# A change to a kernel

A Trainium2 kernel in Tile. Each change is traced through the code before it is run; then its result is given, and at the end why.

## The inputs

From the reference program:

~~~python
D_MODEL = 2048
BATCH = 1
SEQ = 256
DEPTH = 1
GRID_W = 64
CTX_LEN = 256
N_HEADS_ATTN = 16
HEAD_DIM = 64
D_ATTN = N_HEADS_ATTN * HEAD_DIM
D_MIX = D_MODEL
D_CONV = D_MIX - D_ATTN
N_CONV_GROUPS = 16
CONV_WIDTH = 3
WIN_H = 8
WIN_W = 16
ROW_BLOCK = 2
D_FF = 5632
ROPE_BASE = 10000.0
EPS = 1e-6
N_MOD = 9
SPLITS = (D_ATTN, 2 * D_ATTN, 3 * D_ATTN, 3 * D_ATTN + D_CONV, 3 * D_ATTN + 2 * D_CONV)
D_IN = 3 * D_ATTN + 3 * D_CONV
kernel_name = "hybrid_na_shortconv_macaron_dit_layer"
_drawn_inputs = setup_inputs
def setup_inputs(seed: int = 0) -> dict:
    key = jax.random.key(seed)
    ks = jax.random.split(key, 24)
    f32 = jnp.float32
    L, D = DEPTH, D_MODEL
    def nrm(k, shape, s):
        return jax.random.normal(k, shape, f32) * s
    def gain(k, shape):
        return 1.0 + 0.05 * jax.random.normal(k, shape, f32)
    return {
        "x": nrm(ks[0], (BATCH, SEQ, D), 1.0),
        "c": nrm(ks[1], (BATCH, D), 1.0),
        "ctx": nrm(ks[2], (BATCH, CTX_LEN, D), 1.0),
        "c_ctx": nrm(ks[3], (D,), 1.0),
        "w_ada": nrm(ks[4], (L, D, N_MOD * D), 0.5 * D ** -0.5),
        "b_ada": nrm(ks[5], (L, N_MOD * D), 0.02),
        "ff1_norm": gain(ks[6], (L, D)),
        "ff1_w_in": nrm(ks[7], (L, D, 2 * D_FF), D ** -0.5),
        "ff1_w_out": nrm(ks[8], (L, D_FF, D), D_FF ** -0.5),
        "mix_norm": gain(ks[9], (L, D)),
        "w_in": nrm(ks[10], (L, D, D_IN), D ** -0.5),
        "q_norm": gain(ks[11], (L, HEAD_DIM)),
        "k_norm": gain(ks[12], (L, HEAD_DIM)),
        "rpb": nrm(ks[13], (L, N_HEADS_ATTN, 2 * WIN_H - 1, 2 * WIN_W - 1), 0.1),
        "conv_w": nrm(ks[14], (L, CONV_WIDTH, D_CONV), CONV_WIDTH ** -0.5),
        "conv_b": nrm(ks[15], (L, D_CONV), 0.02),
        "out_norm_attn": gain(ks[16], (L, D_ATTN)),
        "out_norm_conv": gain(ks[17], (L, D_CONV)),
        "w_out": nrm(ks[18], (L, D_MIX, D), D_MIX ** -0.5),
        "ff2_norm": gain(ks[19], (L, D)),
        "ff2_w_in": nrm(ks[20], (L, D, 2 * D_FF), D ** -0.5),
        "ff2_w_out": nrm(ks[21], (L, D_FF, D), D_FF ** -0.5),
    }
def setup_inputs(seed=0):
    import zlib
    import numpy as np
    out = dict(_drawn_inputs(seed))
    spreads = {}
    factors = {'ff1_norm': 7.116,
     'mix_norm': 2.911,
     'q_norm': 8.0,
     'k_norm': 8.0,
     'rpb': 40.716,
     'conv_b': 64.0,
     'out_norm_attn': 25.79,
     'out_norm_conv': 25.75,
     'ff2_norm': 8.0}
    for name, (base, spread) in spreads.items():
        noise = np.random.default_rng([zlib.crc32(name.encode()), seed]).standard_normal(out[name].shape)
        drawn = base * np.exp(spread * noise) if base else spread * noise
        out[name] = __import__('jax').numpy.asarray(drawn.astype(out[name].dtype))
    for name, factor in factors.items():
        out[name] = (out[name] * factor).astype(out[name].dtype)
    return out
~~~

## The kernel

This version passes the check below.

~~~python
from collections import deque
from contextlib import ExitStack
import numpy as np
import concourse.bacc as bacc
import concourse.bass as bass
import concourse.tile as tile
from concourse import mybir
from concourse.bass_utils import run_bass_kernel_spmd
F32 = mybir.dt.float32
F32R = mybir.dt.float32r
BF16 = mybir.dt.bfloat16
AF = mybir.ActivationFunctionType
ALU = mybir.AluOpType
P = 128
D = 2048
KT = D // P
S = 256
L = 256
T = S + L
DFF = 5632
NF = DFF // P
CH = 4
NCH = NF // CH
H = 16
HD = 64
DA = 1024
GW = 64
WIN_H, WIN_W = 8, 16
EPS = 1e-6
RB = 2 * WIN_W - 1
BIG = 1.0e30
LEAD = 8
NU = 2
N_PE = 4
N1, N2 = 1, 3
QKV = (0, 2, 4, 3, 1, 5)
D1, D2, D3 = 5.0, 3.0, 5.0
C_FF1, C_MIX, C_FF2, C_ON, C_CW, C_CB, C_BADA = 0, 16, 32, 48, 64, 88, 96
N_PRM = 96 + 9 * KT
class Weights:
    def __init__(self, nc, pool, ahead_dma=3, ahead_split=2):
        self.nc, self.pool = nc, pool
        self.ad, self.asp = ahead_dma, ahead_split
        self.todo = deque()
        self.loaded = deque()
        self.ready = deque()
    def plan(self, aps, whole=False):
        self.todo.extend((ap, whole) for ap in aps)
    def _load(self):
        ap, whole = self.todo.popleft()
        n = ap.shape[-1]
        raw = self.pool.tile([P, 1024], F32, tag="wraw", bufs=4, name="wraw")
        self.nc.sync.dma_start(out=raw[:, :n], in_=ap)
        self.loaded.append((raw, n, whole))
    def _split(self):
        raw, n, whole = self.loaded.popleft()
        if whole:
            self.ready.append((None, None, raw))
            return
        hi = self.pool.tile([P, 1024], F32R, tag="whi", bufs=3, name="whi")
        lo = self.pool.tile([P, 1024], F32R, tag="wlo", bufs=3, name="wlo")
        self.nc.scalar.copy(out=hi[:, :n], in_=raw[:, :n])
        self.nc.vector.tensor_sub(lo[:, :n], raw[:, :n], hi[:, :n].bitcast(F32))
        self.ready.append((hi, lo, raw))
    def next(self):
        while self.todo and len(self.loaded) + len(self.ready) < self.ad + 1:
            self._load()
        while self.loaded and len(self.ready) < self.asp + 1:
            self._split()
            if self.todo:
                self._load()
        return self.ready.popleft()
def build(nc, tc, ctx, I, out):
    dve, act, pe, pool = nc.vector, nc.scalar, nc.tensor, nc.gpsimd
    ctx.enter_context(tc.manual_schedule(engines={mybir.EngineType.PE}))
    cp = ctx.enter_context(tc.tile_pool(name="const", bufs=1))
    xp = ctx.enter_context(tc.tile_pool(name="state", bufs=1))
    wp = ctx.enter_context(tc.tile_pool(name="weights", bufs=4))
    npl = ctx.enter_context(tc.tile_pool(name="norm", bufs=1))
    ps = ctx.enter_context(tc.tile_pool(name="psum", bufs=8, space=bass.MemoryType.PSUM))
    def bank(name):
        return ps.tile([P, 512], F32, tag="bank", bufs=8, name=name)
    def work(name, n=T):
        return npl.tile([P, T], F32, tag="work", bufs=4, name=name)[:, :n]
    clock = [0.0]
    side = []
    def go(gen, after=0.0):
        side.append([clock[0] + after, gen])
    def tick(us):
        clock[0] += us
        for e in list(side):
            if e[0] <= clock[0]:
                d = next(e[1], None)
                if d is None:
                    side.remove(e)
                else:
                    e[0] = clock[0] + d
    def flush():
        while side:
            e = min(side, key=lambda e: e[0])
            d = next(e[1], None)
            if d is None:
                side.remove(e)
            else:
                e[0] += d
    cT = cp.tile([P, KT, 2], F32, name="cT")
    nc.sync.dma_start(out=cT, in_=I["cT"])
    xg = [xp.tile([P, 4, T], F32, tag=f"x{g}", name=f"x{g}") for g in range(4)]
    X = [xg[k // 4][:, k % 4, :] for k in range(KT)]
    for g in range(4):
        nc.sync.dma_start(out=xg[g], in_=I["x"][:, 4 * g : 4 * g + 4, :])
    prm = cp.tile([P, N_PRM], F32, name="prm")
    nc.sync.dma_start(out=prm, in_=I["prm"])
    ident = cp.tile([P, P], F32, name="ident")
    nc.sync.dma_start(out=ident, in_=I["ident"])
    sel = cp.tile([P, 2], F32, name="sel")
    nc.sync.dma_start(out=sel, in_=I["sel"])
    ones = cp.tile([P, P], F32, name="ones")
    dve.memset(ones, 1.0)
    nhalf = cp.tile([P, 32], F32, name="nhalf")
    dve.memset(nhalf, -0.5)
    sc = cp.tile([P, 2 * KT + 30], F32, name="sc")
    dve.memset(sc[:, 2 * KT :], 0.0)
    act.activation(sc[:, : 2 * KT], cT.rearrange("p k v -> p (k v)"), AF.Silu)
    def cvec(kk):
        return sc[:, 2 * kk : 2 * kk + 32]
    def pcol(c):
        return prm[:, c : c + 1]
    def bada(s, dt):
        return pcol(C_BADA + s * KT + dt)
    mods = cp.tile([P, 9, KT, 2], F32, name="mods")
    pool.memset(mods, 0.0)
    gsc = cp.tile([P, 3, KT, 2], F32, name="gsc")
    hgate = cp.tile([P, 2, KT, 2], F32, name="hgate")
    half = cp.tile([P, 2], F32, name="half")
    b1 = cp.tile([P, KT], F32, name="b1")
    dve.tensor_scalar(out=b1, in0=prm[:, C_BADA + KT : C_BADA + 2 * KT], scalar1=1.0, scalar2=None, op0=ALU.add)
    W = Weights(nc, wp)
    def split_tiles(k):
        hh = xp.tile([P, T], F32R, tag=f"hhi{k}", name=f"hhi{k}")
        hl = xp.tile([P, T], F32R, tag=f"hlo{k}", name=f"hlo{k}")
        return hh, hl
    def mm3(o, w, x, first, last):
        (wh, wl), (xh, xl) = w, x
        pe.matmul(o, lhsT=wh, rhs=xh, start=first, stop=False, skip_group_check=True)
        pe.matmul(o, lhsT=wh, rhs=xl, start=False, stop=False, skip_group_check=True)
        pe.matmul(o, lhsT=wl, rhs=xh, start=False, stop=last, skip_group_check=True)
    def rsqrt_cols(src, n, inv):
        v, w, y, t, r = (npl.tile([P, 32], F32, tag=f"rs_{c}", bufs=2 if c == "r" else 1, name=f"rs_{c}")[:, :n] for c in "vwytr")
        dve.tensor_scalar(out=v, in0=src, scalar1=inv, scalar2=EPS, op0=ALU.mult, op1=ALU.add)
        pool.tensor_tensor(out=y, in0=v, in1=nhalf[:, :n], op=ALU.pow)
        dve.tensor_scalar(out=w, in0=v, scalar1=-0.5, scalar2=None, op0=ALU.mult)
        dve.tensor_mul(t, y, y)
        dve.tensor_mul(t, t, w)
        dve.scalar_tensor_tensor(out=r, in0=t, scalar=1.5, in1=y, op0=ALU.add, op1=ALU.mult)
        return r
    def col_sums(st, c0, sq, nt, first, last):
        for j in range(nt):
            pe.matmul(st[:, c0 + j : c0 + j + 1], lhsT=sq[:, j * P : (j + 1) * P], rhs=ones[:, 0:1],
                      start=(first and j == 0), stop=last, skip_group_check=True)
    class Stat:
        def __init__(self, n, feats, name, acc=None):
            self.n, self.feats, self.name, self.seen = n, feats, name, 0
            self.acc = npl.tile([P, T], F32, tag="accsq", bufs=1, name=name + "_acc")[:, :n] if acc is None else acc
        def add(self, src, early=False):
            n = self.n
            self.seen += 1
            if self.seen == 1:
                act.activation(self.acc, src, AF.Square)
                return
            if early:
                self.sq = work(self.name + "_sq", n)
            else:
                self.sq = npl.tile([P, T], F32, tag="sq", bufs=2, name=self.name + "_sq")
            act.activation(self.sq[:, :n], src, AF.Square)
            self.whole = early
            if early or self.seen < self.feats // P:
                dve.tensor_add(self.acc, self.acc, self.sq[:, :n])
        def sums(self):
            nt = self.n // P
            self.st = bank("stat")
            col_sums(self.st, 0, self.acc, nt, True, self.whole)
            if not self.whole:
                col_sums(self.st, 0, self.sq, nt, False, True)
        def spread(self):
            n, nt = self.n, self.n // P
            self.r = r = rsqrt_cols(self.st[:, :nt], nt, 1.0 / self.feats)
            dg = npl.tile([P, T], F32, tag="sq", bufs=2, name="diag")
            for j in range(nt):
                q = dg[:, j * P : (j + 1) * P]
                if j % 2:
                    act.activation(q, ident, AF.Copy, scale=r[:, j : j + 1])
                else:
                    dve.tensor_scalar(out=q, in0=ident, scalar1=r[:, j : j + 1], scalar2=None, op0=ALU.mult)
            self.now = bank("spread")[:, :n]
            pe.matmul(self.now, lhsT=ones, rhs=dg[:, :n], start=True, stop=True)
            self.R = npl.tile([P, T], F32, tag="R", bufs=1, name=self.name + "_R")[:, :n]
            act.copy(out=self.R, in_=self.now)
        def finish(self):
            self.sums()
            self.spread()
        def rows(self):
            o, self.now = self.now if self.now is not None else self.R, None
            return o
    def make_h(k, stat, n, sec_shift, T_):
        hh, hl = split_tiles(k)
        t = work("h_raw", T_)
        R = stat.rows()
        for v in range(T_ // S):
            sl = slice(v * S, (v + 1) * S)
            dve.tensor_mul(t[:, sl], X[k][:, sl], R[:, sl])
            dve.tensor_scalar(out=t[:, sl], in0=t[:, sl], scalar1=gsc[:, n, k, v : v + 1],
                              scalar2=mods[:, sec_shift, k, v : v + 1], op0=ALU.mult, op1=ALU.add)
            act.copy(out=hh[:, sl], in_=t[:, sl])
            dve.tensor_sub(hl[:, sl], t[:, sl], hh[:, sl].bitcast(F32))
        return hh, hl
    def make_u(k, n, uhi, ulo):
        t = work("u_raw", S)
        dve.tensor_scalar(out=t, in0=X[k][:, :S], scalar1=gsc[:, n, k, 0:1], scalar2=None, op0=ALU.mult)
        act.copy(out=uhi[:, k, :], in_=t)
        dve.tensor_sub(ulo[:, k, :], t, uhi[:, k, :].bitcast(F32))
    def shift_products(o, sec, k, w, first, last):
        g = k % 4
        v = mods[:, sec : sec + 2].rearrange("p s k v -> p (s k v)")[:, 2 * k : 2 * k + 32]
        pe.matmul(o[32 * g : 32 * g + 32, :], lhsT=v, rhs=w, start=first, stop=last, tile_position=(0, 32 * g),
                  skip_group_check=True)
    def ada_jobs():
        two = [(s, dt) for s in (2, 3, 4) for dt in range(KT)]
        one = [(s, dt) for s in (5, 6, 7, 8) for dt in range(KT)]
        order = two[N_PE:KT] + [j for i in range(2 * KT) for j in (two[KT + i], one[2 * i], one[2 * i + 1])]
        for s, dt in order:
            for h in range(2):
                yield (s, dt, h)
    jobs = ada_jobs()
    turn = [0]
    def ada_step(ada_t, junk, cb):
        j = next(jobs, None)
        if j is None:
            return False
        s, dt, h = j
        nv = 2 if s < 5 else 1
        a = ada_t[turn[0] % len(ada_t)]
        turn[0] += 1
        nc.sync.dma_start(out=a, in_=I["w_ada_t"][s - 2, dt, :, h * 1024 : (h + 1) * 1024])
        for v in range(nv):
            m, acc = mods[:, s, dt, v : v + 1], half[:, v : v + 1]
            dve.tensor_tensor_reduce(out=junk, in0=a, in1=cb[:, v, h * 1024 : (h + 1) * 1024], scale=1.0,
                                     scalar=acc if h else bada(s, dt), op0=ALU.mult, op1=ALU.add,
                                     accum_out=m if h else acc)
        if h == 1:
            if s in (2, 8):
                dve.tensor_scalar(out=hgate[:, 0 if s == 2 else 1, dt, :nv], in0=mods[:, s, dt, :nv], scalar1=0.5,
                                  scalar2=None, op0=ALU.mult)
            if s in (4, 7):
                n = 1 if s == 4 else 2
                dve.tensor_scalar(out=gsc[:, n, dt, :nv], in0=mods[:, s, dt, :nv], scalar1=1.0,
                                  scalar2=pcol((C_MIX if n == 1 else C_FF2) + dt), op0=ALU.add, op1=ALU.mult)
        return True
    def gate_project(dt):
        pa = bank("ada")
        for j in range(2):
            a = W.next()[2].rearrange("p (k c) -> p k c", c=P)
            for i in range(8):
                g = i % 4
                pe.matmul(pa[32 * g : 32 * g + 32, :P], lhsT=cvec(8 * j + i), rhs=a[:, i, :],
                          start=(j == 0 and i < 4), stop=(j == 1 and i >= 4), tile_position=(0, 32 * g),
                          skip_group_check=True)
        am = work("am", P)
        act.copy(out=am, in_=pa[:, :P])
        yield 2.0
        pm = pa[:, P : P + 2]
        pe.matmul(pm, lhsT=am, rhs=sel, start=True, stop=True)
        dve.tensor_scalar(out=hgate[:, 0, dt, :], in0=pm, scalar1=bada(2, dt), scalar2=0.5, op0=ALU.add, op1=ALU.mult)
    def ff_gate(pl, pa, pb, T_, R=None, sw=None):
        sa, gr = work("sa", T_), work("gr", T_)
        if R is None:
            act.activation(sa, pa[:, :T_], AF.Silu)
            dve.tensor_mul(gr, sa, pb[:, :T_])
        else:
            dve.tensor_mul(sa, pa[:, :T_], R)
            act.activation(sa, sa, AF.Silu, bias=sw[:, 0:1])
            dve.tensor_mul(gr, pb[:, :T_], R)
            dve.scalar_tensor_tensor(out=gr, in0=gr, scalar=sw[:, 2:3], in1=sa, op0=ALU.add, op1=ALU.mult)
        gh = pl.tile([P, T], F32R, tag="ghi", bufs=LEAD, name="ghi")
        gl = pl.tile([P, T], F32R, tag="glo", bufs=LEAD, name="glo")
        act.copy(out=gh[:, :T_], in_=gr)
        dve.tensor_sub(gl[:, :T_], gr, gh[:, :T_].bitcast(F32))
        return gh, gl
    def ff_order(done):
        order = [("in", f) for f in range(done, LEAD)]
        if done == CH:
            for dt in range(N_PE):
                order.insert(2 * dt + 1 if dt < 3 else len(order), ("gate", dt))
        for c in range(NCH):
            order.append(("out", c))
            order += [("in", f) for f in range(LEAD + c * CH, min(LEAD + (c + 1) * CH, NF))]
        return order
    def ff_plan(win, wout, done):
        for what, i in ff_order(done):
            if what == "in":
                W.plan([win(2 * i + ab, hf) for ab in range(2) for hf in range(2)])
            elif what == "gate":
                W.plan([I["w_ada_g"][i, j] for j in range(2)], whole=True)
            else:
                W.plan([wout[dp, i] for dp in range(KT // 2)])
    def ff(pl, hs, T_, n, done, background, finish, G=None):
        G = G if G is not None else {}
        us = 24 * (T_ * 0.4167 + 2) / 1e3
        for what, i in ff_order(done):
            if what == "in":
                banks = []
                for ab in range(2):
                    o = bank("ff_ab")
                    for hf in range(2):
                        wh, wl, _ = W.next()
                        for j in range(8):
                            k = hf * 8 + j
                            cs = slice(j * P, (j + 1) * P)
                            mm3(o[:, :T_], (wh[:, cs], wl[:, cs]), [t[:, :T_] for t in hs[k]], k == 0, k == KT - 1)
                        background()
                        tick(us)
                    banks.append(o)
                G[i] = ff_gate(pl, banks[0], banks[1], T_)
            elif what == "gate":
                gen = gate_project(i)
                go(gen, next(gen))
            else:
                for dp in range(KT // 2):
                    wh, wl, _ = W.next()
                    os_ = [bank("ff_o"), bank("ff_o")]
                    for fs in (range(CH - 1), (CH - 1,)):
                        for d in range(2):
                            for j in fs:
                                cs = slice((d * CH + j) * P, (d * CH + j + 1) * P)
                                mm3(os_[d][:, :T_], (wh[:, cs], wl[:, cs]), [t[:, :T_] for t in G[i * CH + j]],
                                    j == 0, j == CH - 1)
                    background()
                    for d in range(2):
                        k = 2 * dp + d
                        for v in range(T_ // S):
                            sl = slice(v * S, (v + 1) * S)
                            dve.scalar_tensor_tensor(out=X[k][:, sl], in0=os_[d][:, sl],
                                                     scalar=hgate[:, n, k, v : v + 1], in1=X[k][:, sl],
                                                     op0=ALU.mult, op1=ALU.add)
                        if i == NCH - 1:
                            finish(k)
                    tick(us)
                for j in range(CH):
                    del G[i * CH + j]
    W.plan([I["ff1_w0"][k] for k in range(KT)])
    ff_plan(lambda b, hf: I["ff1_w1"][b - 2 * CH, hf], I["ff1_w2"], CH)
    W.plan([I["w_qkv"][g, j] for g in QKV for j in range(8)])
    W.plan([I["w_bcu"][i, hf] for ch in range(8) for i in (8 + ch, 16 + ch, ch) for hf in range(2)])
    W.plan([I["w_out"][d, hf] for dg in (range(8), range(8, 16)) for hf in range(2) for d in dg])
    ff_plan(lambda b, hf: I["ff2_w1"][b, hf], I["ff2_w2"], 0)
    with ExitStack() as e1:
        fp = e1.enter_context(tc.tile_pool(name="ff1", bufs=1))
        cb = fp.tile([P, 2 * D], F32, tag="area0", name="cb")
        area = fp.tile([P, 2 * D], F32, tag="area1", name="area")
        part = area[:, : 3 * T].rearrange("p (b t) -> p b t", t=T)
        ada_t = [area[:, 3 * T + 1024 * i : 3 * T + 1024 * (i + 1)] for i in range(2)]
        junk = area[:, 3 * T + 2048 :].bitcast(BF16)
        hs = []
        with ExitStack() as e0:
            sp = e0.enter_context(tc.tile_pool(name="start", bufs=2))
            def ada_load(dt):
                t = []
                for j in range(4):
                    a = sp.tile([P, 4, 2 * P], F32, tag="a0", bufs=8, name="a0")
                    nc.sync.dma_start(out=a, in_=I["w_ada_n"][dt, :, 4 * j : 4 * j + 4, :])
                    t.append(a)
                return t
            def ada_project(tiles, kk):
                pa = bank("ada")
                for j in range(4):
                    a = tiles[j]
                    for g in range(4):
                        pe.matmul(pa[32 * g : 32 * g + 32, : 2 * P], lhsT=cvec(4 * j + g), rhs=a[:, g, :],
                                  start=(j == 0), stop=(j == 3), tile_position=(0, 32 * g), skip_group_check=True)
                am = ada_t[kk % 2][:, : 2 * P]
                act.copy(out=am, in_=pa[:, : 2 * P])
                return pa, am
            def ada_columns(dt, pa, am):
                pm = pa[:, 2 * P : 2 * P + 4]
                for s in range(2):
                    pe.matmul(pm[:, 2 * s : 2 * s + 2], lhsT=am[:, s * P : (s + 1) * P], rhs=sel, start=True, stop=True)
                dve.tensor_scalar(out=mods[:, 0, dt, :], in0=pm[:, 0:2], scalar1=bada(0, dt), scalar2=None, op0=ALU.add)
                dve.tensor_scalar(out=gsc[:, 0, dt, :], in0=pm[:, 2:4], scalar1=b1[:, dt : dt + 1],
                                  scalar2=pcol(C_FF1 + dt), op0=ALU.add, op1=ALU.mult)
            stat = Stat(T, D, "s1")
            for k in range(KT):
                stat.add(X[k], early=True)
            W.ad = W.asp = 1
            tiles = ada_load(0)
            stat.sums()
            nxt = ada_project(tiles, 0)
            stat.spread()
            ada_columns(0, *nxt)
            hs.append(make_h(0, stat, 0, 0, T))
            acc = [None] * 8
            for k in range(KT):
                tiles = ada_load(k + 1) if k + 1 < KT else None
                wh, wl, _ = W.next()
                for n, b in enumerate((5, 0, 6, 1, 7, 2, 3, 4)):
                    if n == N1 and tiles:
                        nxt = ada_project(tiles, k + 1)
                    if n == N2 and tiles:
                        ada_columns(k + 1, *nxt)
                        hs.append(make_h(k + 1, stat, 0, 0, T))
                    cs = slice(b * P, (b + 1) * P)
                    if b < 5:
                        if k == 0:
                            acc[b] = bank("ff_ab")
                        mm3(acc[b], (wh[:, cs], wl[:, cs]), hs[k], k == 0, k == KT - 1)
                    else:
                        o = bank("ff_p")
                        mm3(o, (wh[:, cs], wl[:, cs]), hs[k], True, True)
                        acc[b] = part[:, b - 5, :]
                        if k == 0:
                            act.copy(out=acc[b], in_=o)
                        else:
                            dve.tensor_add(acc[b], acc[b], o)
            W.ad, W.asp = 3, 2
            nc.sync.dma_start(out=cb, in_=I["crow"].to_broadcast([P, 2 * D]))
            act.activation(cb, cb, AF.Silu)
            cb = cb.rearrange("p (v d) -> p v d", v=2)
        with ExitStack() as e0:
            gp = e0.enter_context(tc.tile_pool(name="ff1g", bufs=1))
            G = {f: ff_gate(gp, acc[2 * f], acc[2 * f + 1], T) for f in range(CH)}
            count = [0]
            def background():
                count[0] += 1
                ada_step(ada_t, junk, cb)
                if count[0] <= 16:
                    ada_step(ada_t, junk, cb)
            stat = Stat(T, D, "s2")
            u = []
            def finish(k):
                if not u:
                    while ada_step(ada_t, junk, cb):
                        pass
                    u.append(fp.tile([P, KT, S], F32R, tag="area0", name="uhi"))
                    u.append(fp.tile([P, KT, S], F32R, tag="area1", name="ulo"))
                stat.add(X[k])
                make_u(k, 1, *u)
            ff(gp, hs, T, 0, CH, background, finish, G)
        qo = [bank("qkv") for _ in range(2)]
        sp_ = bank("shift")
        raws = []
        for j in range(8):
            wh, wl, wr = W.next()
            raws.append(wr)
            for kk in range(2):
                k = 2 * j + kk
                cs = slice(kk * 512, (kk + 1) * 512)
                for tb in range(2):
                    x2 = [t[:, k, tb * P : (tb + 1) * P] for t in u]
                    mm3(qo[tb], x2, (wh[:, cs], wl[:, cs]), k == 0, k == KT - 1)
            if j % 2:
                for i in range(4):
                    k = 2 * j - 2 + i
                    shift_products(sp_, 3, k, raws[j - 1 + i // 2][:, i % 2 * 512 : i % 2 * 512 + 512], k < 4, k >= 12)
            if j == 1:
                stat.sums()
            if j == 3:
                stat.spread()
        am = work("am")
        act.copy(out=am, in_=sp_)
        sw = bank("shiftb")
        pe.matmul(sw, lhsT=sel[:, 0:1].to_broadcast([P, P]), rhs=am, start=True, stop=True)
        swb = npl.tile([P, T], F32, tag="sq", bufs=2, name="swb")
        act.copy(out=swb, in_=sw)
        q0 = [work("qk_raw") for _ in range(2)]
        for tb in range(2):
            dve.scalar_tensor_tensor(out=q0[tb], in0=qo[tb], scalar=stat.r[:, tb : tb + 1], in1=swb,
                                     op0=ALU.mult, op1=ALU.add)
    with ExitStack() as e2:
        mp = e2.enter_context(tc.tile_pool(name="mix", bufs=1))
        hs = [None] * KT
        rope = mp.tile([P, 2, 2, HD], F32, tag="qk_res", bufs=2, name="rope")
        nc.sync.dma_start(out=rope, in_=I["rope"])
        qkn = mp.tile([P, 2, 2, HD], F32, name="qkn")
        nc.sync.dma_start(out=qkn.rearrange("p a b c -> p (a b c)"), in_=I["qkn"].to_broadcast([P, 4 * HD]))
        mask = mp.tile([P, 1, GW], F32, name="mask")
        nc.sync.dma_start(out=mask[:, 0, :], in_=I["mask"])
        tab = mp.tile([P, 2, 2, 2, HD], F32, name="tab")
        qT = mp.tile([P, H // 2, S], F32, name="qT")
        kT = mp.tile([P, H // 2, T], F32, tag="kT", name="kT")
        vt = mp.tile([P, T // P, DA], F32, tag="vt", name="vt")
        aT = [X[k][:, S:] for k in range(8)]
        yT = [X[8 + k][:, S:] for k in range(8)]
        NB = [mp.tile([P, T], F32, tag=f"nb{i}", name=f"nb{i}") for i in range(2)]
        for t in NB:
            pool.memset(t[:, S:], 0.0)
        def head_group(which, g, os_, done=False):
            n = len(os_)
            raws = os_
            if not done:
                raws = [work("qk_raw") for _ in os_]
                for raw, o in zip(raws, os_):
                    act.copy(out=raw, in_=o)
            ss = npl.tile([P, 32], F32, tag="qk_ss", bufs=2, name="qk_ss")
            for tb, raw in enumerate(raws):
                sq = npl.tile([P, T], F32, tag="sq", bufs=2, name="qk_sq")
                act.activation(sq, raw, AF.Square)
                dve.tensor_reduce(out=ss[:, 8 * tb : 8 * tb + 8], in_=sq.rearrange("p (h d) -> p h d", d=HD),
                                  axis=mybir.AxisListType.X, op=ALU.add)
            yield D1
            r = rsqrt_cols(ss[:, : 8 * n], 8 * n, 1.0 / HD)
            yield D2
            for tb, raw in enumerate(raws):
                r3 = raw.rearrange("p (h d) -> p h d", d=HD)
                dve.tensor_mul(r3, r3, r[:, 8 * tb : 8 * tb + 8].unsqueeze(2).to_broadcast([P, 8, HD]))
                res = mp.tile([P, 512], F32, tag="qk_res", bufs=2, name="qk_res")
                res3 = res.rearrange("p (h d) -> p h d", d=HD)
                if tb < 2:
                    t2 = npl.tile([P, T], F32, tag="sq", bufs=2, name="qk_t2")
                    dve.tensor_mul(res3, r3, tab[:, which, tb, 0:1, :].to_broadcast([P, 8, HD]))
                    r5 = raw.rearrange("p (h z s i) -> p h z s i", z=2, s=2, i=16)
                    t5 = t2.rearrange("p (h z s i) -> p h z s i", z=2, s=2, i=16)
                    sn = tab[:, which, tb, 1:2, :].rearrange("p o (z s i) -> p o z s i", z=2, s=2)
                    for s in range(2):
                        dve.tensor_mul(t5[:, :, :, s, :], r5[:, :, :, 1 - s, :],
                                       sn[:, :, :, s, :].to_broadcast([P, 8, 2, 16]))
                    dve.tensor_add(res, res, t2)
                else:
                    dve.tensor_mul(res3, r3, qkn[:, 1, 0:1, :].to_broadcast([P, 8, HD]))
                yield D3
                pt = bank("qk_t")
                for j in range(4):
                    pe.transpose(pt[:, j * P : (j + 1) * P], res[:, j * P : (j + 1) * P], ident)
                dst = qT if which == 0 else kT
                act.copy(out=dst[:, 4 * g : 4 * g + 4, tb * P : (tb + 1) * P],
                         in_=pt.rearrange("p (j t) -> p j t", t=P))
        def qkv_group(g):
            which, gg = g // 2, g % 2
            tbs = 2 if which == 0 else 4
            o = [bank("qkv") for _ in range(tbs)]
            for j in range(8):
                wh, wl, _ = W.next()
                for kk in range(2):
                    k = 2 * j + kk
                    if hs[k] is None:
                        hs[k] = make_h(k, stat, 1, 3, T)
                    cs = slice(kk * 512, (kk + 1) * 512)
                    for tb in range(tbs):
                        xh, xl = (t[:, tb * P : (tb + 1) * P] for t in hs[k])
                        mm3(o[tb], (xh, xl), (wh[:, cs], wl[:, cs]), k == 0, k == KT - 1)
                tick(tbs * 1.3)
            if which == 2:
                for tb in range(tbs):
                    act.copy(out=vt[:, tb, gg * 512 : (gg + 1) * 512], in_=o[tb])
            else:
                gen = head_group(which, gg, o)
                go(gen, next(gen))
        acc2 = npl.tile([P, T], F32, tag="accsq", bufs=1, name="mix_acc")
        stat_a, stat_c = Stat(S, DA, "sa", acc2[:, :S]), Stat(S, DA, "sc", acc2[:, S:])
        def attn_unit(pr, qb):
            nbs = []
            for h in range(2):
                hd = 2 * pr + h
                bs = mp.tile([P, 4, GW], F32, tag="bias", bufs=2, name="bias")
                rpb = I["rpb"]
                for r in range(2):
                    src = bass.AP(tensor=rpb.tensor,
                                  offset=(hd * (2 * WIN_H - 1) + WIN_H - 1 - (2 * qb + r)) * GW * RB + WIN_W - 1,
                                  ap=[[RB - 1, GW], [GW * RB, 4], [1, GW]])
                    nc.sync.dma_start(out=bs[r * GW : (r + 1) * GW], in_=src)
                nbs.append(bs)
            yield 2.0
            for h in range(2):
                pool.tensor_sub(NB[h][:, :S].rearrange("p (r w) -> p r w", w=GW), mask.to_broadcast([P, 4, GW]),
                                nbs[h])
            yield 2.0
            so = [bank("score"), bank("score")]
            for h in range(2):
                pe.matmul(so[h], lhsT=qT[64 * h : 64 * h + 64, pr, qb * P : (qb + 1) * P],
                          rhs=kT[64 * h : 64 * h + 64, pr, :], start=True, stop=True)
            pbs = []
            ms = mp.tile([P, 2], F32, tag="mx", bufs=2, name="mx")
            sm = mp.tile([P, 2], F32, tag="sm", bufs=2, name="sm")
            rs = mp.tile([P, 2], F32, tag="rs", bufs=2, name="rs")
            for h in range(2):
                pb = mp.tile([P, T], F32, tag="prob", bufs=3, name="prob")
                dve.tensor_tensor_reduce(out=pb, in0=so[h], in1=NB[h], scale=1.0, scalar=3.0e38, op0=ALU.add,
                                         op1=ALU.min, accum_out=ms[:, h : h + 1])
                act.activation(pb, pb, AF.Exp, bias=ms[:, h : h + 1], scale=-1.0, accum_out=sm[:, h : h + 1])
                pbs.append(pb)
            yield 2.0
            dve.reciprocal(out=rs, in_=sm)
            for h in range(2):
                dve.tensor_scalar(out=pbs[h], in0=pbs[h], scalar1=rs[:, h : h + 1], scalar2=None, op0=ALU.mult)
            yield 2.0
            PT = []
            for h in range(2):
                pt = bank("pt")
                for j in range(4):
                    pe.transpose(pt[:, j * P : (j + 1) * P], pbs[h][:, j * P : (j + 1) * P], ident)
                t = mp.tile([P, 4, P], F32, tag="pt", bufs=3, name="ptT")
                act.copy(out=t, in_=pt.rearrange("p (j t) -> p j t", t=P))
                PT.append(t)
            yield 2.0
            o = bank("av")
            for j in range(4):
                for h in range(2):
                    hd = 2 * pr + h
                    pe.matmul(o[64 * h : 64 * h + 64, :P], lhsT=vt[:, j, hd * HD : (hd + 1) * HD], rhs=PT[h][:, j, :],
                              start=(j == 0), stop=(j == 3), tile_position=(0, 64 * h), skip_group_check=True)
            a = aT[pr][:, qb * P : (qb + 1) * P]
            act.copy(out=a, in_=o[:, :P])
            if qb == 1:
                stat_a.add(aT[pr])
        def conv_tail(ch, c_, u_, b_):
            us = work("us", S)
            act.copy(out=us, in_=u_[:, :S])
            z = work("z", S + 2)
            pool.memset(z[:, 0:1], 0.0)
            pool.memset(z[:, S + 1 : S + 2], 0.0)
            dve.tensor_mul(z[:, 1 : S + 1], us, c_[:, :S])
            y = yT[ch]
            dve.tensor_scalar(out=y, in0=z[:, 0:S], scalar1=pcol(C_CW + ch), scalar2=pcol(C_CB + ch),
                              op0=ALU.mult, op1=ALU.add)
            for j in (1, 2):
                dve.scalar_tensor_tensor(out=y, in0=z[:, j : j + S], scalar=pcol(C_CW + 8 * j + ch), in1=y,
                                         op0=ALU.mult, op1=ALU.add)
            dve.tensor_mul(y, y, b_[:, :S])
            stat_c.add(y)
        def conv(ch):
            banks = []
            for i in range(3):
                o = bank("bcu")
                for hf in range(2):
                    wh, wl, _ = W.next()
                    for j in range(8):
                        k = hf * 8 + j
                        cs = slice(j * P, (j + 1) * P)
                        mm3(o[:, :S], (wh[:, cs], wl[:, cs]), [t[:, :S] for t in hs[k]], k == 0, k == KT - 1)
                    tick(2.6)
                banks.append(o)
            conv_tail(ch, *banks)
        ys = [None] * KT
        def out_norm(first, stat, src):
            stat.sums()
            yield 1.0
            stat.spread()
            yield 2.0
            for k in range(8):
                hh, hl = split_tiles(first + k)
                dve.scalar_tensor_tensor(out=src[k], in0=src[k], scalar=pcol(C_ON + first + k), in1=stat.rows(),
                                         op0=ALU.mult, op1=ALU.mult)
                act.copy(out=hh[:, :S], in_=src[k])
                dve.tensor_sub(hl[:, :S], src[k], hh[:, :S].bitcast(F32))
                ys[first + k] = (hh, hl)
                if k % 2:
                    yield 0.5
        for w in range(2):
            for tb in range(2):
                for c in range(2):
                    dve.scalar_tensor_tensor(out=tab[:, w, tb, c, :], in0=rope[:, tb, c, :],
                                             scalar=(-(HD ** -0.5) if w == 0 else 1.0), in1=qkn[:, w, c, :],
                                             op0=ALU.mult, op1=ALU.mult)
        gen = head_group(0, 0, q0, True)
        go(gen, next(gen))
        for g in QKV[1:3]:
            qkv_group(g)
        for u in range(8):
            go(attn_unit(u // 2, u % 2), 4.0 + 12.0 * u)
        for g in QKV[3:]:
            qkv_group(g)
        units = []
        for u in range(8, 16):
            units.append(attn_unit(u // 2, u % 2))
            go(units[-1], 8.0 + 10.0 * (u - 8))
        for ch in range(8):
            conv(ch)
            if ch == 6:
                while any(e[1] in units for e in side):
                    tick(1.0)
                go(out_norm(0, stat_a, aT))
        while side:
            tick(1.0)
        assert ys[7] is not None
        go(out_norm(8, stat_c, yT))
        assert len(side) == 1
        stat = Stat(S, D, "s3")
        for dg in (range(8), range(8, 16)):
            ob = [bank("wo") for _ in range(4)]
            for hf in range(2):
                for d in dg:
                    o = ob[d % 4][:, S * (d // 4 % 2) : S * (d // 4 % 2) + S]
                    wh, wl, _ = W.next()
                    for j in range(8):
                        k = hf * 8 + j
                        cs = slice(j * P, (j + 1) * P)
                        mm3(o, (wh[:, cs], wl[:, cs]), [t[:, :S] for t in ys[k]],
                            k == 0 and d // 4 % 2 == 0, k == KT - 1)
                    tick(2.6)
                    if hf == 1:
                        dve.scalar_tensor_tensor(out=X[d][:, :S], in0=o, scalar=mods[:, 5, d, 0:1],
                                                 in1=X[d][:, :S], op0=ALU.mult, op1=ALU.add)
                        stat.add(X[d][:, :S])
                        if d == 0:
                            u = [mp.tile([P, KT, S], F32R, tag=t, name=t) for t in ("vt", "kT")]
                        make_u(d, 2, *u)
        fo = [bank("ff_ab") for _ in range(2 * NU)]
        sp_ = bank("shift")
        for b in range(2 * NU):
            for hf in range(2):
                wh, wl, wr = W.next()
                for j in range(8):
                    k = hf * 8 + j
                    cs = slice(j * P, (j + 1) * P)
                    mm3(fo[b][:, :S], (wh[:, cs], wl[:, cs]), [t[:, k, :] for t in u], k == 0, k == KT - 1)
                for j in range(8):
                    k = hf * 8 + j
                    shift_products(sp_[:, b * P : (b + 1) * P], 6, k, wr[:, j * P : (j + 1) * P], k < 4, k >= 12)
                if (b, hf) == (0, 0):
                    stat.sums()
                if (b, hf) == (1, 0):
                    stat.spread()
                    hs = [make_h(k, stat, 2, 6, S) for k in range(KT)]
        am = work("am")
        act.copy(out=am, in_=sp_)
        sw = bank("shiftt")
        for b in range(2 * NU):
            pe.matmul(sw[:, 2 * b : 2 * b + 2], lhsT=am[:, b * P : (b + 1) * P], rhs=sel, start=True, stop=True)
        swc = cp.tile([P, 4 * NU], F32, name="swc")
        dve.tensor_copy(out=swc, in_=sw[:, : 4 * NU])
    with ExitStack() as e3:
        gp = e3.enter_context(tc.tile_pool(name="ff2", bufs=1))
        G = {f: ff_gate(gp, fo[2 * f], fo[2 * f + 1], S, stat.R, swc[:, 4 * f :]) for f in range(NU)}
        def finish2(k):
            nc.sync.dma_start(out=out[:, k, :], in_=X[k][:, :S])
        ff(gp, hs, S, 1, NU, lambda: None, finish2, G)
def _consts():
    ident = np.eye(P, dtype=np.float32)
    sel = np.zeros((P, 2), np.float32)
    for g in range(4):
        for v in range(2):
            sel[32 * g + v, v] = 1.0
    pos = np.arange(S)
    nf = HD // 4
    inv = (np.float32(10000.0) ** (-np.arange(nf, dtype=np.float32) / np.float32(nf))).astype(np.float32)
    rope = np.zeros((S, 2, HD), np.float32)
    for z, ps in enumerate((pos // GW, pos % GW)):
        ang = ps.astype(np.float32)[:, None] * inv[None, :]
        cos, sin = np.cos(ang).astype(np.float32), np.sin(ang).astype(np.float32)
        o = z * 2 * nf
        rope[:, 0, o : o + nf] = cos
        rope[:, 0, o + nf : o + 2 * nf] = cos
        rope[:, 1, o : o + nf] = -sin
        rope[:, 1, o + nf : o + 2 * nf] = sin
    rope = np.ascontiguousarray(rope.reshape(2, P, 2, HD).transpose(1, 0, 2, 3))
    w = np.arange(GW)
    start = np.clip(w - WIN_W // 2, 0, GW - WIN_W)
    m = np.full((GW, GW), BIG, np.float32)
    for q in range(GW):
        m[q, start[q] : start[q] + WIN_W] = 0.0
    mask = np.ascontiguousarray(np.tile(m, (2, 1)))
    return ident, sel, rope, mask
def _arrays(x, c, ctx, c_ctx, w_ada, b_ada, ff1_norm, ff1_w_in, ff1_w_out, mix_norm, w_in, q_norm, k_norm, rpb,
            conv_w, conv_b, out_norm_attn, out_norm_conv, w_out, ff2_norm, ff2_w_in, ff2_w_out):
    cc = np.ascontiguousarray
    def cols(v):
        return np.asarray(v).reshape(-1, P).T
    def dmaj(v):
        return np.asarray(v)[0].T.reshape(KT, P, -1).transpose(1, 0, 2)
    A = {}
    A["x"] = cc(np.concatenate([dmaj(x), dmaj(ctx)], axis=2))
    c2 = np.stack([np.asarray(c)[0], np.asarray(c_ctx)])
    A["cT"] = cc(c2.reshape(2, KT, P).transpose(2, 1, 0))
    A["crow"] = cc(c2.reshape(1, 2 * D))
    A["prm"] = cc(np.concatenate([cols(v) for v in (ff1_norm, mix_norm, ff2_norm, out_norm_attn, out_norm_conv, conv_w,
                                                    conv_b, b_ada)], axis=1))
    wa = np.asarray(w_ada)[0].reshape(D, 9, KT, P)
    A["w_ada_n"] = cc(wa[:, :2].reshape(KT, P, 2, KT, P).transpose(3, 1, 0, 2, 4).reshape(KT, P, KT, 2 * P))
    A["w_ada_g"] = cc(wa[:, 2, :N_PE].reshape(2, 8, P, N_PE, P).transpose(3, 0, 2, 1, 4).reshape(N_PE, 2, P, 1024))
    A["w_ada_t"] = cc(wa[:, 2:].transpose(1, 2, 3, 0))
    A["ident"], A["sel"], A["rope"], A["mask"] = _consts()
    qn, kn = np.asarray(q_norm)[0], np.asarray(k_norm)[0]
    sw = [(i // 32) * 32 + (i + 16) % 32 for i in range(HD)]
    A["qkn"] = cc(np.stack([qn, qn[sw], kn, kn[sw]]).reshape(1, 4 * HD))
    A["rpb"] = cc(np.broadcast_to(np.asarray(rpb).reshape(-1, 1, RB), (H * (2 * WIN_H - 1), GW, RB)).reshape(-1))
    def ff_in(w):
        v = np.asarray(w)[0].reshape(2, 8, P, 2, NF, P)
        return v.transpose(4, 3, 0, 2, 1, 5).reshape(2 * NF, 2, P, 1024)
    def ff_out(w):
        v = np.asarray(w)[0].reshape(NCH, CH, P, KT // 2, 2, P)
        return cc(v.transpose(3, 0, 2, 4, 1, 5).reshape(KT // 2, NCH, P, 1024))
    w0 = np.asarray(ff1_w_in)[0].reshape(KT, P, 2, NF, P)[:, :, :, :CH]
    A["ff1_w0"] = cc(w0.transpose(0, 1, 3, 2, 4).reshape(KT, P, 2 * CH * P))
    A["ff1_w1"] = cc(ff_in(ff1_w_in)[2 * CH :])
    A["ff1_w2"] = ff_out(ff1_w_out)
    A["ff2_w1"] = cc(ff_in(ff2_w_in))
    A["ff2_w2"] = ff_out(ff2_w_out)
    wi = np.asarray(w_in)[0]
    A["w_qkv"] = cc(wi[:, : 3 * DA].reshape(8, 2, P, 6, 512).transpose(3, 0, 2, 1, 4).reshape(6, 8, P, 1024))
    A["w_bcu"] = cc(wi[:, 3 * DA :].reshape(2, 8, P, 24, P).transpose(3, 0, 2, 1, 4).reshape(24, 2, P, 1024))
    A["w_out"] = cc(np.asarray(w_out)[0].reshape(2, 8, P, KT, P).transpose(3, 0, 2, 1, 4).reshape(KT, 2, P, 1024))
    return A
def kernel(**inputs):
    arrays = _arrays(**{k: np.asarray(v) for k, v in inputs.items()})
    nc = bacc.Bacc("TRN2", target_bir_lowering=False, num_devices=1, dynamic_dma_scratch_size=1024)
    I = {k: nc.dram_tensor(k, a.shape, mybir.dt.from_np(a.dtype), kind="ExternalInput").ap() for k, a in arrays.items()}
    out = nc.dram_tensor("out_0_dram", (P, KT, S), F32, kind="ExternalOutput").ap()
    with tile.TileContext(nc) as tc, ExitStack() as ctx:
        build(nc, tc, ctx, I, out)
    r = run_bass_kernel_spmd(nc, [arrays], core_ids=[0])
    o = np.asarray(r.results[0]["out_0_dram"])
    return np.ascontiguousarray(o.transpose(2, 1, 0).reshape(1, S, D))
~~~

## The check

Each version is built for the chip and then run in the instruction-level simulator with its race detector on. The run must end, and the outputs must be finite and agree with the reference within bounds. A version can fail by a data race, a semaphore race, a deadlock, NaN or inf, wrong values, a read of memory that it has not written, or a refusal by the build. The simulator fills memory that was never written with NaN and refuses most reads of bytes that still belong to an earlier tile. Tile gives a tile its slot at its first write; tiles of one tag take their slots in the order in which the code first writes them, while other ready work may be reordered; a deadlock over slots is found when the kernel is built.

## Change 1, to the kernel above

~~~diff
--- before.py
+++ after.py
@@ -35,6 +35,7 @@
 N1, N2 = 1, 3
 QKV = (0, 2, 4, 3, 1, 5)
 D1, D2, D3 = 5.0, 3.0, 5.0
+HPJ, HPB = 1, 2
 C_FF1, C_MIX, C_FF2, C_ON, C_CW, C_CB, C_BADA = 0, 16, 32, 48, 64, 88, 96
 N_PRM = 96 + 9 * KT
 class Weights:
@@ -202,15 +203,21 @@
         def rows(self):
             o, self.now = self.now if self.now is not None else self.R, None
             return o
-    def make_h(k, stat, n, sec_shift, T_):
+    def make_h(k, stat, n, sec_shift, T_, split=False, on_act=False):
         hh, hl = split_tiles(k)
         t = work("h_raw", T_)
         R = stat.rows()
-        for v in range(T_ // S):
-            sl = slice(v * S, (v + 1) * S)
+        step = S if split else T_
+        for c in range(0, T_, step):
+            sl = slice(c, c + step)
             dve.tensor_mul(t[:, sl], X[k][:, sl], R[:, sl])
-            dve.tensor_scalar(out=t[:, sl], in0=t[:, sl], scalar1=gsc[:, n, k, v : v + 1],
-                              scalar2=mods[:, sec_shift, k, v : v + 1], op0=ALU.mult, op1=ALU.add)
+            for v in range(c // S, (c + step) // S):
+                s2 = slice(v * S, (v + 1) * S)
+                g, a = gsc[:, n, k, v : v + 1], mods[:, sec_shift, k, v : v + 1]
+                if on_act and v == T_ // S - 1:
+                    act.activation(t[:, s2], t[:, s2], AF.Identity, bias=a, scale=g)
+                else:
+                    dve.tensor_scalar(out=t[:, s2], in0=t[:, s2], scalar1=g, scalar2=a, op0=ALU.mult, op1=ALU.add)
             act.copy(out=hh[:, sl], in_=t[:, sl])
             dve.tensor_sub(hl[:, sl], t[:, sl], hh[:, sl].bitcast(F32))
         return hh, hl
@@ -396,7 +403,7 @@
             nxt = ada_project(tiles, 0)
             stat.spread()
             ada_columns(0, *nxt)
-            hs.append(make_h(0, stat, 0, 0, T))
+            hs.append(make_h(0, stat, 0, 0, T, split=True))
             acc = [None] * 8
             for k in range(KT):
                 tiles = ada_load(k + 1) if k + 1 < KT else None
@@ -406,7 +413,7 @@
                         nxt = ada_project(tiles, k + 1)
                     if n == N2 and tiles:
                         ada_columns(k + 1, *nxt)
-                        hs.append(make_h(k + 1, stat, 0, 0, T))
+                        hs.append(make_h(k + 1, stat, 0, 0, T, split=True))
                     cs = slice(b * P, (b + 1) * P)
                     if b < 5:
                         if k == 0:
@@ -444,6 +451,7 @@
                 stat.add(X[k])
                 make_u(k, 1, *u)
             ff(gp, hs, T, 0, CH, background, finish, G)
+        hs = []
         qo = [bank("qkv") for _ in range(2)]
         sp_ = bank("shift")
         raws = []
@@ -464,19 +472,24 @@
                 stat.sums()
             if j == 3:
                 stat.spread()
-        am = work("am")
-        act.copy(out=am, in_=sp_)
-        sw = bank("shiftb")
-        pe.matmul(sw, lhsT=sel[:, 0:1].to_broadcast([P, P]), rhs=am, start=True, stop=True)
-        swb = npl.tile([P, T], F32, tag="sq", bufs=2, name="swb")
-        act.copy(out=swb, in_=sw)
-        q0 = [work("qk_raw") for _ in range(2)]
-        for tb in range(2):
-            dve.scalar_tensor_tensor(out=q0[tb], in0=qo[tb], scalar=stat.r[:, tb : tb + 1], in1=swb,
-                                     op0=ALU.mult, op1=ALU.add)
+            if j >= 4:
+                hs += [make_h(len(hs) + i, stat, 1, 3, T, on_act=True) for i in range(HPJ)]
+        def first_queries():
+            am = work("am")
+            act.copy(out=am, in_=sp_)
+            yield 1.0
+            sw = bank("shiftb")
+            pe.matmul(sw, lhsT=sel[:, 0:1].to_broadcast([P, P]), rhs=am, start=True, stop=True)
+            swb = npl.tile([P, T], F32, tag="sq", bufs=2, name="swb")
+            act.copy(out=swb, in_=sw)
+            raws = [work("qk_raw") for _ in range(2)]
+            for tb in range(2):
+                dve.scalar_tensor_tensor(out=raws[tb], in0=qo[tb], scalar=stat.r[:, tb : tb + 1], in1=swb,
+                                         op0=ALU.mult, op1=ALU.add)
+            yield from head_group(0, 0, raws, True)
     with ExitStack() as e2:
         mp = e2.enter_context(tc.tile_pool(name="mix", bufs=1))
-        hs = [None] * KT
+        hs += [None] * (KT - len(hs))
         rope = mp.tile([P, 2, 2, HD], F32, tag="qk_res", bufs=2, name="rope")
         nc.sync.dma_start(out=rope, in_=I["rope"])
         qkn = mp.tile([P, 2, 2, HD], F32, name="qkn")
@@ -541,7 +554,7 @@
                 for kk in range(2):
                     k = 2 * j + kk
                     if hs[k] is None:
-                        hs[k] = make_h(k, stat, 1, 3, T)
+                        hs[k] = make_h(k, stat, 1, 3, T, on_act=True)
                     cs = slice(kk * 512, (kk + 1) * 512)
                     for tb in range(tbs):
                         xh, xl = (t[:, tb * P : (tb + 1) * P] for t in hs[k])
@@ -659,7 +672,7 @@
                     dve.scalar_tensor_tensor(out=tab[:, w, tb, c, :], in0=rope[:, tb, c, :],
                                              scalar=(-(HD ** -0.5) if w == 0 else 1.0), in1=qkn[:, w, c, :],
                                              op0=ALU.mult, op1=ALU.mult)
-        gen = head_group(0, 0, q0, True)
+        gen = first_queries()
         go(gen, next(gen))
         for g in QKV[1:3]:
             qkv_group(g)
@@ -718,7 +731,9 @@
                     stat.sums()
                 if (b, hf) == (1, 0):
                     stat.spread()
-                    hs = [make_h(k, stat, 2, 6, S) for k in range(KT)]
+                    hs = []
+                if b >= 1:
+                    hs += [make_h(len(hs) + i, stat, 2, 6, S, on_act=True) for i in range(HPB)]
         am = work("am")
         act.copy(out=am, in_=sp_)
         sw = bank("shiftt")
@@ -726,6 +741,8 @@
             pe.matmul(sw[:, 2 * b : 2 * b + 2], lhsT=am[:, b * P : (b + 1) * P], rhs=sel, start=True, stop=True)
         swc = cp.tile([P, 4 * NU], F32, name="swc")
         dve.tensor_copy(out=swc, in_=sw[:, : 4 * NU])
+    while len(hs) < KT:
+        hs.append(make_h(len(hs), stat, 2, 6, S, on_act=True))
     with ExitStack() as e3:
         gp = e3.enter_context(tc.tile_pool(name="ff2", bufs=1))
         G = {f: ff_gate(gp, fo[2 * f], fo[2 * f + 1], S, stat.R, swc[:, 4 * f :]) for f in range(NU)}
~~~

### Trace

1. Hunks in order.
 - `HPJ, HPB = 1, 2`: constants.
 - `make_h`: new `split`, `on_act`. Touches `h_raw` (tag `work`, 4 slots), `hhi{k}`/`hlo{k}`, `R`, `gsc`, `mods`.
 - Two s1 calls get `split=True`.
 - `hs = []` before the first query loop.
 - For `j >= 4` that loop makes one h per trip. The shift/`q0` block becomes generator `first_queries` (tags `work`, `bank`, `sq`).
 - `hs += [None] * (KT - len(hs))`.
 - `qkv_group` uses `on_act=True`.
 - `gen = first_queries()` replaces `head_group(0, 0, q0, True)`.
 - In the `fo` loop, h tiles come two per trip from b = 1. A `while` after the e2 block makes the rest.

2. `make_h` index arithmetic. With T_=512, `split=True`: step 256, c = 0, 256. At c = 0 the inner range is (0, 1), at c = 256 it is (1, 2), so the instructions equal the old ones. With T_=512 unsplit: one multiply over 0:512, then v = 0 on the vector engine and v = 1 on ACT, one copy and one subtraction over 512. With T_=256: v = 0 equals `T_ // S - 1`, so the whole affine goes to ACT. Every column of `t` gets the affine exactly once before `act.copy(out=hh...)`.

3. Is the new activation legal? It computes `func(scale * in + bias)` with both as [P, 1] fp32 SBUF columns. The Trainium skill's ScalarE page allows per-partition pointer operands for both, and lists identity among the cheap functions in every table set, so no table can lack it. Scale is `gsc` (gain times 1 + modulation) and bias is `mods`, the same roles as `scalar1` with mult and `scalar2` with add. Input and output are the same fp32 range in SBUF, elementwise. The cross-engine steps, DVE multiply, ACT affine, ACT copy, DVE subtraction, are dependencies of tile `t`, tracked as such. The widened `dve.tensor_mul` has `X[k]` in SBUF and `R`, which may be PSUM on the first call: one PSUM input only, 512 fp32, one bank.

4. First query loop. Who has written what `make_h(0, stat, 1, 3, T)` reads at j = 4? `stat.sums()` runs at j = 1 and `stat.spread()` at j = 3, so `now` and `R` exist. `mods[:, 3]` and `gsc[:, 1]` for both v come from `ada_step` with nv = 2 for s = 3, 4. The first `finish` drains it by `while ada_step(ada_t, junk, cb): pass`. `X[k]` is final, since `finish(k)` follows its last update. Trips j = 4, 5, 6, 7 give k = 0, 1, 2, 3. The comprehension evaluates `len(hs) + i` before the extension, with i = 0 only.

5. Do the new `hhi0..3` writes overwrite tiles still needed? Their previous holders are the s1 h tiles, last read by the ff1 "in" matmuls, all earlier on PE. The loop itself reads `u` in `area0`/`area1`, other tags. Without `hs = []` the list would begin with the 16 old tiles; the reset closes that. `ff` received the old list before the reset and has finished.

6. PSUM banks near the move. Through the loop: `qo` 2, `sp_` 1, stat 1, spread 1, so 5. Spread is released after `act.copy(out=self.R...)` and the first multiply. `first_queries` up to its first yield copies `sp_` to `am`, which frees `sp_`. Then `qkv_group(2)` takes 4: live 2 + 4 = 6. After its first trip `tick(4 * 1.3)` passes 5.2 ≥ 1.0 and the generator takes `shiftb`: 7. Its readers free it and `qo`. The eighth slot stays spare; PE is in program order and never waits for something placed behind it: the j = 0 matmuls need the o banks, hs[0], hs[1] and their weight tiles.

7. `work` slots, 4. First-write order: `h_raw` 0..3, `am`, raws 2, `h_raw` 4.. . `h_raw` 3 waits on nothing later. `am` needs the end of the shift products on PE. The two raws need `sw`, a PE instruction after g = 2, j = 0. Could `h_raw` 4 be needed before that? It is needed by PE at j = 2, after `sw`. No cycle.
 The head group of g = 2 later needs 4 raws together. Does the first generator finish first? Clocks from its start: resume at 5.2 (next due 10.2), 10.4 (13.4), 15.6 (20.6), 20.8 (25.8), 26.0 ends. g = 2 ends at 41.6, so both old raws have all their readers emitted. Closed.

8. Names captured late by the generator. `qo`, `sp_`, `stat` are read at 5.2 µs of g = 2. The rebindings `sp_ = bank("shift")` and `stat = Stat(S, D, "s3")` come far later. `head_group` is defined before `gen` runs. `raws` and `am` inside are local. `stat.r` is in `rs_r` with 2 slots; the next `rsqrt_cols` comes at 10.4, after the read. `swb` in `sq` follows `diag`; its two readers are emitted at once, before the head group's squares. `tab` is written before `gen`. `am` and the raws come from `npl`, which outlives e1, and `qo` from `ps`.

9. `hs += [None] * 12` gives length 16. In g = 2 entries 0..3 are ready at j = 0, 1; j = 2 makes 4 and 5, the last j = 7 makes 14 and 15. Is the context half of X intact? `aT` and `yT` overwrite `X[k][:, S:]` in attention, conv and `out_norm`, which start after g = 4. `R` has one slot and its next writer is `out_norm`; it still holds s2 here.

10. `fo` loop. At (0,0) sums; at (1,0) spread, `hs = []`, then two. Trips (1,0), (1,1), (2,0), (2,1), (3,0), (3,1) give 6 × 2 = 12, k = 0..11. The `while` adds 12..15, so `ff` gets 16 entries. Does anything in the loop use the slots `hhi{k}`? `ys` held them, last read by the `w_out` matmuls, earlier on PE; the `fo` matmuls read `u` from `vt`/`kT`. Banks: fo 4, shift, stat, spread = 7, then `shiftt` in their place.

11. The late four: `h_raw` writes follow `am` in tag order; `am` is released by the four small matmuls already placed. They read X, `R`, `gsc[:, 2]`, `mods[:, 6]`, none in the closed `mix` pool. X changes only at ff2's "out" steps, later in the code and tracked. `stat.R` keeps its slot, no later Stat follows. `mods` section 6 and `gsc` n = 2 have v = 0 written (nv = 1) and `make_h` reads only v = 0 of them here.

12. The scheduler's simulated time has no role in `side`. `assert ys[7] is not None` and `len(side) == 1` depend on the conv phase, where the shortened or lengthened first generator is long gone. No tile is added beyond existing tags, so no space growth.

13. Weighing: no step ended in a fault. The riskiest new access is the deferred read of `qo`, `sp_` and `stat.r` beside the four banks of `qkv_group(2)`. It is closed by `tick(tbs * 1.3)` after trip 0, with 7 of 8 banks live, and the generator ending at 26.0. Remaining doubt is a builder rule on the Identity activation or a slot order. The forecast is a pass.

Verdict before the run: it passes the check (chance of passing: 92 in 100).

### Result

The version passed the check.

## Why change 1 passed

A near version deadlocked:

~~~text
DeadlockException: Deadlock detected!
Tile hhi0_16092 (needed by I-16097, InstTensorCopy from kernel.py::221) is waiting for a slot of tag 'hhi0' (without tag= or offset=, a tile's tag is its name) of pool 'state' (bufs=1); all of that tag's slots are held by hhi0_16085.
Tile hhi2_16144 (needed by I-16149, InstTensorCopy from kernel.py::221) is waiting for a slot of tag 'hhi2' (without tag= or offset=, a tile's tag is its name) of pool 'state' (bufs=1); all of that tag's slots are held by hhi2_16137.
[cut]
~~~

From that version to this one:

~~~diff
--- before.py
+++ after.py
@@ -474,5 +474,5 @@
                 stat.spread()
             if j >= 4:
-                hs += [make_h(len(hs), stat, 1, 3, T, on_act=True) for _ in range(HPJ)]
+                hs += [make_h(len(hs) + i, stat, 1, 3, T, on_act=True) for i in range(HPJ)]
         def first_queries():
             am = work("am")
@@ -734,5 +734,5 @@
                     hs = []
                 if b >= 1:
-                    hs += [make_h(len(hs), stat, 2, 6, S, on_act=True) for _ in range(HPB)]
+                    hs += [make_h(len(hs) + i, stat, 2, 6, S, on_act=True) for i in range(HPB)]
         am = work("am")
         act.copy(out=am, in_=sp_)
~~~

The break point is the h index where two tiles are made per trip. A list comprehension is evaluated completely before `hs +=` extends the list, so `len(hs)` is constant inside it. In `make_h(len(hs) + i, ...) for i in range(HPB)` with `HPB` = 2, the `i` gives k = 0, 1, then 2, 3, up to 10, 11 over the six trips with `b >= 1`. The `while` adds 12 to 15, so each `hhi{k}`/`hlo{k}` tag is written once for ff2.

The near version lacks `i` and makes k = 0, 0, 2, 2 and so on. The message fits: `hhi0_16092` waits while `hhi0_16085` holds the only slot (bufs=1), and the same stands for `hhi2`. The holder sits in `hs[0]` and the waiter in `hs[1]`. `ff` reads both in every "in" group, so the holder's last reader comes after the first matmul that needs the waiter, on a PE kept in program order. That cycle is the likely closing of the wait, since the message names only the slots.

The rule is the evaluation order seen in the code, with the one-slot tag that the message confirms. With `HPJ` = 1, `i` is always 0, so the query-loop line acts the same in both versions. The deadlock arises in the build, so it reaches no chip.

The trace in hindsight. The forecast was right. Step 10 decided it, with "k = 0..11" from 6 × 2 and the `while` adding 12 to 15, resting on step 4's remark that `len(hs) + i` is evaluated "before the extension". Step 8 is false in one detail: it has `sp_` read at 5.2 µs, but `act.copy(out=am, in_=sp_)` stands before the first `yield`, so it is issued by `next(gen)` before `qkv_group(2)` starts, as step 6 says. Step 13 repeats the slip when it counts `sp_` among the deferred reads; only `qo` and `stat.r` are read late, and the forecast does not depend on it. Step 10 did not say that dropping `i` would repeat each even index against a one-slot tag, and step 13 ranked the deferred read in `first_queries` as riskiest, where the near version broke elsewhere. The pass settles, for the simulator and build, the doubts left in step 13 about the Identity activation and the slot order.

To carry over. When a list is extended by a comprehension whose index comes from `len` of that same list, write out the indices for each trip. A repeated index asks a one-slot tag for a second tile while the first is still to be read.
